# A change to a kernel

A Trainium2 kernel in Tile for eight cores. Each change is traced through the code before it is run; then its result is given, and at the end why.

## The inputs

From the reference program:

~~~python
D_MODEL = 2048
BATCH = 1
SEQ = 512
DEPTH = 1
RET_HEADS = 8
RET_QK_DIM = 128
RET_V_DIM = 128
RET_QK_WIDTH = RET_HEADS * RET_QK_DIM
RET_WIDTH = RET_HEADS * RET_V_DIM
CONV_WIDTH = D_MODEL // 2
CONV_GROUPS = 8
CONV_K = 3
CHUNK = 128
N_BRANCH = 2
ROPE_BASE = 10000.0
EPS = 1e-6
COL_SIZES = (RET_QK_WIDTH, RET_QK_WIDTH, RET_WIDTH, RET_WIDTH,
             CONV_WIDTH, CONV_WIDTH, CONV_WIDTH, CONV_WIDTH,
             N_BRANCH * D_MODEL)
COL_SPLITS = tuple(int(c) for c in np.cumsum(COL_SIZES)[:-1])
IN_COLS = int(sum(COL_SIZES))
BRANCH_WIDTH = RET_WIDTH
kernel_name = "hybrid_retention_shortconv_gated_block"
_drawn_inputs = setup_float32
def setup_float32(seed: int = 0) -> dict:
    key = jax.random.key(0)
    ks = jax.random.split(key, 12)
    f32 = jnp.float32
    x = jax.random.normal(ks[0], (BATCH, SEQ, D_MODEL), f32)
    norm_gain = 1.0 + 0.02 * jax.random.normal(ks[1], (DEPTH, D_MODEL), f32)
    w_in = jax.random.normal(ks[2], (DEPTH, D_MODEL, IN_COLS), f32) * D_MODEL ** -0.5
    base_logit = jnp.log(2.0 ** (5.0 + jnp.arange(RET_HEADS, dtype=f32)) - 1.0)
    decay_logit_fwd = base_logit[None] + 0.1 * jax.random.normal(ks[3], (DEPTH, RET_HEADS), f32)
    decay_logit_bwd = base_logit[None] + 0.1 * jax.random.normal(ks[4], (DEPTH, RET_HEADS), f32)
    ret_gn_gain = 1.0 + 0.02 * jax.random.normal(ks[5], (DEPTH, RET_WIDTH), f32)
    conv_w = jax.random.normal(ks[6], (DEPTH, CONV_K, CONV_WIDTH), f32) * CONV_K ** -0.5
    w_branch = jax.random.normal(ks[7], (DEPTH, N_BRANCH, BRANCH_WIDTH, D_MODEL), f32) * BRANCH_WIDTH ** -0.5
    w_out = jax.random.normal(ks[8], (DEPTH, D_MODEL, D_MODEL), f32) * D_MODEL ** -0.5
    final_gain = 1.0 + 0.02 * jax.random.normal(ks[9], (D_MODEL,), f32)
    return {"x": x, "norm_gain": norm_gain, "w_in": w_in,
            "decay_logit_fwd": decay_logit_fwd, "decay_logit_bwd": decay_logit_bwd,
            "ret_gn_gain": ret_gn_gain, "conv_w": conv_w, "w_branch": w_branch,
            "w_out": w_out, "final_gain": final_gain}
def setup_float32(seed=0):
    import zlib
    import numpy as np
    out = dict(_drawn_inputs(seed))
    spreads = {}
    factors = {'norm_gain': 3.16, 'ret_gn_gain': 8.0, 'final_gain': 2.784}
    for name, (base, spread) in spreads.items():
        noise = np.random.default_rng([zlib.crc32(name.encode()), seed]).standard_normal(out[name].shape)
        drawn = base * np.exp(spread * noise) if base else spread * noise
        out[name] = __import__('jax').numpy.asarray(drawn.astype(out[name].dtype))
    for name, factor in factors.items():
        out[name] = (out[name] * factor).astype(out[name].dtype)
    return out
def setup_inputs():
    return {k: jnp.asarray(v).astype(jnp.bfloat16) for k, v in setup_float32(0).items()}
~~~

## The kernel

This version passes the check below.

~~~python
import numpy as np
from concourse import bass, mybir
from concourse.libnrt import PhysicalAddress
from concourse.masks import make_identity
from concourse.replica_groups import get_dma_mask_from_physical, logical_to_physical_core_id
F32 = mybir.dt.float32
BF16 = mybir.dt.bfloat16
ACT = mybir.ActivationFunctionType
OP = mybir.AluOpType
AX = mybir.AxisListType
ENG = mybir.EngineType
S = 512
D = 2048
NK = 16
EPS = 1e-6
SET_LN_EXP = "natural_log_exp_and_others"
SET_TANH = "exp_and_others"
LOCAL = [0, 1, 2, 3, 4, 5]
SHARED = [6, 7, 8, 11, 12, 13, 9, 10, 14, 15]
NS1 = 6
KORDER = LOCAL + SHARED
TA = 384
TB = S - TA
def input_shard_spec():
    return {}
def _rope_tables():
    pos = np.arange(S, dtype=np.float32)
    inv = (np.float32(10000.0) ** (-np.arange(0, 128, 2, dtype=np.float32) / 128)).astype(np.float32)
    ang = inv[:, None] * pos[None, :]
    cos, sin = np.cos(ang), np.sin(ang)
    return (
        np.concatenate([cos, cos], 0).astype(np.float32),
        np.concatenate([-sin, sin], 0).astype(np.float32),
    )
def kernel(tc, ins, outs):
    nc = tc.nc
    out = outs[0]
    groups = [list(range(8))]
    x, w_in = ins["x"], ins["w_in"]
    cos_np, sin_np = _rope_tables()
    cos_d = nc.inline_tensor(cos_np, name="rope_cos")
    sin_d = nc.inline_tensor(sin_np, name="rope_sin")
    mm = nc.tensor.matmul
    act = nc.scalar.activation
    tt = nc.vector.tensor_tensor
    ts = nc.vector.tensor_scalar
    stt = nc.vector.scalar_tensor_tensor
    with (
        tc.sbuf_pool(name="big", bufs=1) as big,
        tc.sbuf_pool(name="wk", bufs=1) as wk,
        tc.psum_pool(name="ps", bufs=1) as ps,
    ):
        xs = [big.tile([128, 4, 256], BF16, name=f"xs{i}") for i in range(3)]
        rows = big.tile([128, 1024], BF16, name="rows")
        hL = {k: big.tile([128, S], BF16, name=f"hL{k}") for k in LOCAL}
        hs_own = [big.tile([128, n, 64], BF16, name=f"hs_own{n}") for n in (NS1, 10 - NS1)]
        hs_all = [big.tile([128, 8, n, 64], BF16, name=f"hs_all{n}") for n in (NS1, 10 - NS1)]
        rb_own = big.tile([128, 64], F32, name="rb_own")
        rb_all = big.tile([128, 8, 64], F32, name="rb_all")
        wA = [big.tile([128, 6, 128], BF16, name=f"wA{k}") for k in range(NK)]
        wB = [big.tile([128, 4, 2, 128], BF16, name=f"wB{k}") for k in range(4)]
        wm = [big.tile([128, 4, 2, 256], BF16, name=f"wm{k}", tag=f"wm{k}") for k in range(4)]
        wbr = [big.tile([128, 8, 256], BF16, name=f"wbr{i}") for i in range(2)]
        wo = big.tile([128, NK, 256], BF16, name="wo")
        br_all = [big.tile([128, 8, S], BF16, name=f"br_all{i}") for i in range(2)]
        mg_all = [big.tile([128, 8, 2, n], BF16, name=f"mg_all{i}") for i, n in enumerate((TA, TB))]
        fin_all = [big.tile([128, 8, 136], F32, name=f"fin_all{i}") for i in range(4)]
        xc = big.tile([128, 4, 256], BF16, name="xc")
        rb = rb_all[:].rearrange("p r t -> p (r t)")
        def b16(nm, n=S, tag=None):
            return wk.tile([128, n], BF16, name=nm, tag=tag or nm)
        def f32(nm, n=S, tag=None):
            return wk.tile([128, n], F32, name=nm, tag=tag or nm)
        bank_n = [0]
        def bank(i, dt=F32, n=S):
            bank_n[0] += 1
            return ps.tile([128, n], dt, name=f"b{i}_{bank_n[0]}", tag=f"b{i}")
        ident = b16("ident", 128)
        make_identity(nc, ident[:])
        def load_strip(i, c0, eng):
            eng.dma_start(out=xs[i][:], in_=x[0, :, c0 : c0 + 256].rearrange("(b p) d -> p b d", p=128))
        gsm = wk.tile([16, 128], BF16, name="gsm")
        load_strip(0, 0, nc.sync)
        nc.sync.dma_start(out=gsm[:], in_=ins["norm_gain"][0, :].rearrange("(k p) -> k p", p=128))
        pid = nc.partition_id()
        warm = b16("warm")
        nc.vector.memset(warm[:], 0.0)
        shared = [rb_all, *hs_all, *br_all, *mg_all, *fin_all]
        with (
            tc.collective(replica_groups=groups, shared_outs=[t[:] for t in shared], sems=11) as cc,
            tc.manual_schedule(engines={ENG.PE, ENG.Activation, ENG.DVE, ENG.Pool, ENG.SP}),
        ):
            def bcast(i, dst, src, pattern):
                inc = cc.remote_dma_broadcast_einops(dst[:], src[:], remote_sem=cc.sems[i], repeat=pattern)
                cc.wait_inc(cc.sems[i], inc, acquire=[dst[:]])
            def routes(arm):
                rank = arm.logical % 8
                phys = [logical_to_physical_core_id(arm.logical - rank + r, arm.node_id_4) for r in range(8)]
                return rank, PhysicalAddress.from_phys(phys[0]), [get_dma_mask_from_physical(p, phys[0]) for p in phys]
            def send_to_rank0(i, buf):
                for arm in tc.SwitchCoreId([ENG.Pool], n=128):
                    rank, to, masks = routes(arm)
                    if rank:
                        cc.remote_dma(
                            buf[:, rank, :],
                            buf[:, 0, :],
                            remote_sem=cc.sems[i],
                            pid=to.pnc,
                            routing_id=to.rid,
                            dma_engine_mask=masks[rank],
                        )
                    else:
                        cc.wait_inc(cc.sems[i], sum(m.bit_count() for m in masks[1:]), acquire=[buf[:, 1:8, :]])
            csm = wk.tile([4, 128], BF16, name="csm")
            def load_wA(k, eng, j0=0, j1=6):
                r = w_in[0, k * 128 : (k + 1) * 128, 0:8192].rearrange("p (j c) -> p j c", j=8)
                eng.dma_start(out=wA[k][:, j0:j1, :], in_=r[:, j0:j1, bass.ds(pid * 128, 128)])
            def load_wB(q, eng):
                r = w_in[0, q * 512 : (q + 1) * 512, 0:8192].rearrange("(k p) (j c) -> p k j c", p=128, j=8)
                for g in range(2):
                    eng.dma_start(out=wB[q][:, :, g, :], in_=r[:, :, 6 + g, bass.ds(pid * 128, 128)])
            own = x[0, bass.ds(pid * 64, 64), :]
            load_wA(0, nc.scalar, 0, 3)
            load_wA(0, nc.sync, 3, 6)
            for h in range(2):
                nc.scalar.dma_start(
                    out=rows[h * 64 : (h + 1) * 64, 384:1024], in_=own[:, 768 + h * 640 : 768 + (h + 1) * 640]
                )
            load_wA(1, nc.sync)
            load_strip(1, 256, nc.sync)
            load_wA(2, nc.sync)
            for h in range(2):
                nc.scalar.dma_start(
                    out=rows[h * 64 : (h + 1) * 64, 0:384], in_=own[:, h * 384 : (h + 1) * 384]
                )
            load_wA(3, nc.sync)
            load_strip(2, 512, nc.sync)
            load_wA(4, nc.sync)
            load_wA(5, nc.sync)
            lgt = wk.tile([128, 2], BF16, name="lgt")
            for i, nm in enumerate(("decay_logit_fwd", "decay_logit_bwd")):
                nc.gpsimd.dma_start(out=lgt[:, i : i + 1], in_=ins[nm][0:1, bass.ds(pid, 1)].broadcast_to([128, 1]))
            nc.gpsimd.dma_start(out=csm[0:3, :], in_=ins["conv_w"][0, :, bass.ds(pid * 128, 128)])
            nc.gpsimd.dma_start(out=csm[3:4, :], in_=ins["ret_gn_gain"][:, bass.ds(pid * 128, 128)])
            onesf = f32("onesf", 128)
            nc.gpsimd.memset(onesf[:], 1.0)
            ones = b16("ones", 128)
            nc.gpsimd.memset(ones[:], 1.0)
            eps = f32("eps", 1)
            nc.gpsimd.memset(eps[:], EPS)
            ub = b16("ub", S + 2)
            nc.gpsimd.memset(ub[:, 0:1], 0.0)
            nc.gpsimd.memset(ub[:, S + 1 : S + 2], 0.0)
            diff = f32("diff", 896)
            nc.gpsimd.iota(diff[:], [[1, 896]], base=-384, channel_multiplier=-1, allow_small_or_imprecise_dtypes=True)
            nc.scalar.preload_act_table_set(SET_LN_EXP)
            i2 = f32("i2", 64)
            tt(i2[:], ident[:, 0:64], ident[:, 64:128], OP.add)
            ident2 = b16("ident2", 128)
            ts(ident2[:], ident[:], 2.0, None, OP.mult)
            perm = b16("perm", 128)
            nc.vector.tensor_copy(perm[:, 0:64], ident[:, 64:128])
            nc.vector.tensor_copy(perm[:, 64:128], ident[:, 0:64])
            accA = [bank(2 + i) for i in range(6)]
            gT = f32("gT", 16)
            cT = f32("cT", 4)
            def rhs_of(k, r0=0, r1=8):
                if k in hL:
                    return hL[k][:, r0 * 64 : r1 * 64]
                n = SHARED.index(k)
                return hs_all[0][:, r0:r1, n, :] if n < NS1 else hs_all[1][:, r0:r1, n - NS1, :]
            def as_out(ap, k):
                return ap if k in hL else ap.rearrange("p (r t) -> p r t", t=64)
            def step_a(k, i0=0, i1=6):
                for i in range(i0, i1):
                    mm(
                        as_out(accA[i][:], k),
                        wA[k][:, i, :],
                        rhs_of(k),
                        start=k == KORDER[0],
                        stop=k == KORDER[-1],
                    )
            tpn = [0]
            def transp(k):
                si, off = k // 2, (k % 2) * 128
                tp = bank(tpn[0] % 2, BF16)
                tpn[0] += 1
                for b in range(4):
                    nc.tensor.transpose(tp[:, b * 128 : (b + 1) * 128], xs[si][:, b, off : off + 128], ident[:])
                ts(hL[k][:], tp[:], gT[:, k : k + 1], None, OP.mult)
            def warm_up(n):
                for _ in range(n):
                    mm(accA[5][:], warm[:, 0:128], warm[:], start=True, stop=True)
            warm_up(6)
            pt = bank(0, BF16, 16)
            nc.tensor.transpose(pt[:], gsm[:], ident[0:16, 0:16])
            tpn[0] += 1
            nc.vector.tensor_copy(gT[:], pt[:])
            transp(0)
            transp(1)
            warm_up(2)
            step_a(0)
            sp = bank(tpn[0] % 2, BF16, 640)
            tpn[0] += 1
            for i in range(5):
                nc.tensor.transpose(sp[:, i * 128 : (i + 1) * 128], rows[:, (3 + i) * 128 : (4 + i) * 128], ident[:])
            spv = sp[:].rearrange("p (i h t) -> p i h t", i=5, h=2)
            for p0, pn, part in ((0, 3, 0), (3, 2, 1)):
                for h in range(2):
                    tt(
                        hs_own[part][:, h * pn : (h + 1) * pn, :],
                        spv[:, p0 : p0 + pn, h, :],
                        gT[:, 6 + h * 5 + p0 : 6 + h * 5 + p0 + pn].unsqueeze(2).broadcast_to([128, pn, 64]),
                        OP.mult,
                    )
                bcast((0, 10)[part], hs_all[part], hs_own[part], "R p k t -> S p R k t")
            nc.gpsimd.memset(wA[6][0:1, 0, 0:2], 0.0)
            sqj = b16("sqj", 1024)
            ssq = f32("ssq", 1)
            act(sqj[:], rows[:], ACT.Square, accum_out=ssq[:])
            step_a(1, 0, 3)
            transp(2)
            transp(3)
            step_a(1, 3, 6)
            ssd = f32("ssd", 64)
            ts(ssd[:], i2[:], ssq[:], None, OP.mult)
            step_a(2)
            sb = bank(tpn[0] % 2, F32, 64)
            tpn[0] += 1
            mm(sb[:], onesf[:], ssd[:], start=True, stop=True)
            rbl = f32("rbl", 64)
            act(rbl[:], sb[:], ACT.Ln, scale=1.0 / D, bias=eps[:])
            act(rb_own[:], rbl[:], ACT.Exp, scale=-0.5)
            bcast(1, rb_all, rb_own, "R p t -> S p R t")
            step_a(3)
            transp(4)
            transp(5)
            step_a(4)
            step_a(5)
            pt2 = bank(tpn[0] % 2, BF16, 4)
            nc.tensor.transpose(pt2[:], csm[:], ident[0:4, 0:4])
            ts(cT[:], pt2[:], 0.5, None, OP.mult)
            cos, sin = f32("cos"), f32("sin")
            fgain = b16("fgain", 256)
            for k in SHARED[:6]:
                load_wA(k, nc.sync)
            nc.sync.dma_start(out=cos[:], in_=cos_d[:, :])
            nc.sync.dma_start(out=sin[:], in_=sin_d[:, :])
            for k in SHARED[6:]:
                load_wA(k, nc.sync)
            for q in range(4):
                load_wB(q, nc.sync)
            for q in range(4):
                r = w_in[0, q * 512 : (q + 1) * 512, 8192:12288].rearrange("(k p) (b d) -> p k b d", p=128, b=2)
                for b in range(2):
                    nc.sync.dma_start(out=wm[q][:, :, b, :], in_=r[:, :, b, bass.ds(pid * 256, 256)])
            for b in (1, 0):
                nc.sync.dma_start(
                    out=wbr[b][:],
                    in_=ins["w_branch"][0, b].rearrange("(k p) d -> p k d", p=128)[:, :, bass.ds(pid * 256, 256)],
                )
            nc.sync.dma_start(
                out=wo[:], in_=ins["w_out"][0].rearrange("(k p) d -> p k d", p=128)[:, :, bass.ds(pid * 256, 256)]
            )
            nc.sync.dma_start(
                out=xc[:], in_=x[0].rearrange("(b p) d -> p b d", p=128)[:, :, bass.ds(pid * 256, 256)]
            )
            nc.sync.dma_start(
                out=fgain[:], in_=ins["final_gain"][bass.ds(pid * 256, 256)].unsqueeze(0).broadcast_to([128, 256])
            )
            lgf = f32("lgf", 2)
            t_a = f32("t_a", 2)
            act(t_a[:], lgt[:], ACT.Abs)
            act(t_a[:], t_a[:], ACT.Exp, scale=-1.0)
            act(t_a[:], t_a[:], ACT.Ln, bias=1.0)
            ts(lgf[:], lgt[:], 0.0, None, OP.min)
            tt(lgf[:], lgf[:], t_a[:], OP.subtract)
            nlgb = f32("nlgb", 1)
            ts(nlgb[:], lgf[:, 1:2], -1.0, None, OP.mult)
            dec = f32("dec", 896)
            ts(dec[:], diff[:], 0.0, lgf[:, 0:1], OP.max, OP.mult)
            ts(diff[:], diff[:], 0.0, nlgb[:], OP.min, OP.mult)
            tt(dec[:], dec[:], diff[:], OP.add)
            act(dec[:], dec[:], ACT.Exp)
            ts(dec[:], dec[:], 128.0 ** -0.5, None, OP.mult)
            nc.scalar.preload_act_table_set(SET_TANH)
            rb2 = f32("rb2")
            tt(rb2[:], rb, rb, OP.mult)
            tt(cos[:], cos[:], rb, OP.mult)
            tt(sin[:], sin[:], rb, OP.mult)
            for t in range(4):
                nc.vector.memset(fin_all[t][:], 0.0)
            for k in SHARED:
                step_a(k)
            aq, ak, av, agr, acb, acc_c = accA
            qa, ka, tq, tk, vT = b16("qa"), b16("ka"), b16("tq"), b16("tk"), b16("vT")
            ccn, cbn, gcn, grn = b16("ccn"), b16("cbn"), b16("gcn"), b16("grn")
            act(ka[:], ak[:], ACT.Copy)
            tt(tk[:], ak[:], cos[:], OP.mult)
            act(qa[:], aq[:], ACT.Copy)
            tt(tq[:], aq[:], cos[:], OP.mult)
            tt(vT[:], av[:], rb, OP.mult)
            tt(grn[:], agr[:], rb, OP.mult)
            tgr = f32("tgr", tag="diff")
            act(tgr[:], grn[:], ACT.Tanh, scale=0.5)
            def step_b(acc, g, k0, k1):
                for n in range(k0, k1):
                    k = KORDER[n]
                    mm(as_out(acc[:], k), wB[k // 4][:, k % 4, g, :], rhs_of(k), start=n == 0, stop=n == NK - 1)
            acx = bank(0)
            step_b(acx, 0, 0, 9)
            rk = bank(1)
            mm(rk[:], perm[:], ka[:], start=True, stop=True)
            rq = bank(3)
            mm(rq[:], perm[:], qa[:], start=True, stop=True)
            kr, qr = b16("kr"), b16("qr")
            tt(kr[:], rk[:], sin[:], OP.mult)
            tt(kr[:], kr[:], tk[:], OP.add)
            tt(qr[:], rq[:], sin[:], OP.mult)
            tt(qr[:], qr[:], tq[:], OP.add)
            tt(ccn[:], acc_c[:], rb2[:], OP.mult)
            step_b(acx, 0, 9, NK)
            vp = bank(2, BF16)
            for b in range(4):
                nc.tensor.transpose(vp[:, b * 128 : (b + 1) * 128], vT[:, b * 128 : (b + 1) * 128], ident[:])
            vt = b16("vt")
            act(vt[:], vp[:], ACT.Copy)
            ats = []
            for jb in range(4):
                sc = bank([4, 1, 3, 2][jb])
                mm(sc[:], kr[:, jb * 128 : (jb + 1) * 128], qr[:], start=True, stop=True)
                at = b16(f"at{jb}", tag=["qa", "ka", "tq", "tk"][jb])
                tt(at[:], sc[:], dec[:, 384 - 128 * jb : 896 - 128 * jb], OP.mult)
                ats.append(at)
            gconv = bank(5)
            step_b(gconv, 1, 0, 9)
            ob = bank(4)
            for jb in range(4):
                mm(ob[:], vt[:, jb * 128 : (jb + 1) * 128], ats[jb][:], start=jb == 0, stop=jb == 3)
            step_b(gconv, 1, 9, NK)
            ms = bank(0)
            tt(ub[:, 1 : S + 1], acx[:], ccn[:], OP.mult)
            cv = f32("cv")
            act(cv[:], ub[:, 0:S], ACT.Copy, scale=cT[:, 0:1])
            stt(grn[:], tgr[:], 1.0, grn[:], OP.add, OP.mult)
            ts(grn[:], grn[:], cT[:, 3:4], None, OP.mult)
            osq = b16("osq")
            act(osq[:], ob[:], ACT.Square)
            og, bret = b16("og"), b16("bret")
            tt(og[:], ob[:], grn[:], OP.mult)
            stt(cv[:], ub[:, 1 : S + 1], cT[:, 1:2], cv[:], OP.mult, OP.add)
            stt(cv[:], ub[:, 2 : S + 2], cT[:, 2:3], cv[:], OP.mult, OP.add)
            tt(cbn[:], acb[:], rb, OP.mult)
            tt(cbn[:], cbn[:], cv[:], OP.mult)
            tgc = f32("tgc", tag="cv")
            tt(gcn[:], gconv[:], rb, OP.mult)
            act(tgc[:], gcn[:], ACT.Tanh, scale=0.5)
            nc.scalar.preload_act_table_set(SET_LN_EXP)
            mm(ms[:], ones[:], osq[:], start=True, stop=True)
            orr = f32("orr", tag="diff")
            act(orr[:], ms[:], ACT.Ln, scale=1.0 / 128, bias=eps[:])
            act(orr[:], orr[:], ACT.Exp, scale=-0.5)
            nc.scalar.preload_act_table_set(SET_TANH)
            stt(gcn[:], tgc[:], 1.0, gcn[:], OP.add, OP.mult)
            bconv = b16("bconv")
            tt(bconv[:], cbn[:], gcn[:], OP.mult)
            bcast(2, br_all[1], bconv, "R p f -> S p R f")
            tt(bret[:], og[:], orr[:], OP.mult)
            bcast(3, br_all[0], bret, "R p f -> S p R f")
            RNG = [(0, 6), (6, 8)]
            gates = {}
            def gate(h, dt, br, bk):
                r0, r1 = RNG[h]
                n = (r1 - r0) * 64
                acc = bank(bk, F32, n)
                for i, k in enumerate(KORDER):
                    mm(
                        as_out(acc[:], k),
                        wm[k // 4][:, k % 4, br, dt * 128 : (dt + 1) * 128],
                        rhs_of(k, r0, r1),
                        start=i == 0,
                        stop=i == NK - 1,
                    )
                gn = wk.tile([128, n], BF16, name=f"gn{h}{dt}{br}", tag=f"gn{h}")
                tt(gn[:], acc[:], rb[:, r0 * 64 : r1 * 64], OP.mult)
                gs = wk.tile([128, n], F32, name=f"gs{h}{dt}{br}")
                act(gs[:], gn[:], ACT.Tanh, scale=0.5)
                gates[h, dt, br] = gs
            def up(h, bks):
                r0, r1 = RNG[h]
                n = (r1 - r0) * 64
                mg = wk.tile([128, 2, n], BF16, name=f"mg{h}")
                us = {}
                for i, (br, dt) in enumerate([(1, 0), (1, 1), (0, 0), (0, 1)]):
                    acc = bank(bks[i], F32, n)
                    for k in range(8):
                        mm(
                            acc[:],
                            wbr[br][:, k, dt * 128 : (dt + 1) * 128],
                            br_all[br][:, k, r0 * 64 : r1 * 64],
                            start=k == 0,
                            stop=k == 7,
                        )
                    u = wk.tile([128, n], BF16, name=f"u{h}{br}{dt}")
                    stt(u[:], gates[h, dt, br][:], 1.0, acc[:], OP.add, OP.mult)
                    us[br, dt] = u
                    if br == 0:
                        tt(mg[:, dt, :], us[0, dt][:], us[1, dt][:], OP.add)
                bcast(4 + h, mg_all[h], mg, "R p t f -> S p R t f")
            def fin(t, bks):
                h, tl = (0, t) if t < 3 else (1, 0)
                pay = fin_all[t][:, 0, :]
                w = 256 // len(bks)
                for c, bk in enumerate(bks):
                    cols = slice(c * w, (c + 1) * w)
                    acc = bank(bk, F32, w)
                    if t == 3:
                        mm(acc[:], ident2[:], xc[:, t, cols], start=True, stop=False)
                    for k in range(NK):
                        mm(
                            acc[:],
                            mg_all[h][:, k // 2, k % 2, tl * 128 : (tl + 1) * 128],
                            wo[:, k, cols],
                            start=k == 0 and t < 3,
                            stop=k == NK - 1,
                        )
                    sqy = b16(f"sqy{t}{c}", w)
                    if t < 3:
                        y = f32(f"y{t}", 256, tag=f"y{t % 2}")
                        stt(y[:], acc[:], 0.5, xc[:, t, :], OP.mult, OP.add)
                        act(sqy[:], y[:], ACT.Square, accum_out=pay[:, 128:129])
                        tt(pay[:, 0:128].bitcast(BF16), y[:], fgain[:], OP.mult)
                    else:
                        act(sqy[:], acc[:], ACT.Square, scale=0.5, accum_out=pay[:, 128 + c : 129 + c])
                        stt(pay[:, 0:128].bitcast(BF16)[:, cols], acc[:], 0.5, fgain[:, cols], OP.mult, OP.mult)
                send_to_rank0(6 + t, fin_all[t])
            def store(t):
                ot = big.tile([128, 8, 256], BF16, name=f"ot{t}", tag=f"wm{t}")
                st = f32(f"st{t}", 1)
                nc.vector.tensor_reduce(st[:], fin_all[t][:, :, 128:130], axis=AX.XY, op=OP.add)
                act(st[:], st[:], ACT.Ln, scale=1.0 / D, bias=eps[:])
                act(st[:], st[:], ACT.Exp, scale=-0.5)
                v = fin_all[t][:].bitcast(BF16)[:, :, 0:256]
                o = out[0, t * 128 : (t + 1) * 128, :].rearrange("p (r f) -> p r f", r=8)
                for r in (slice(0, 4), slice(4, 8)):
                    ts(ot[:, r, :], v[:, r, :], st[:], None, OP.mult)
                for arm in tc.SwitchCoreId([ENG.SP], n=128):
                    if arm.logical % 8 == 0:
                        for r in (slice(0, 4), slice(4, 8)):
                            nc.sync.dma_start(out=o[:, r, :], in_=ot[:, r, :])
            gate(0, 0, 1, 1)
            gate(0, 1, 1, 2)
            gate(0, 0, 0, 3)
            gate(0, 1, 0, 5)
            up(0, [6, 7, 4, 0])
            gate(1, 0, 1, 1)
            gate(1, 1, 1, 2)
            gate(1, 0, 0, 3)
            gate(1, 1, 0, 5)
            nc.scalar.preload_act_table_set(SET_LN_EXP)
            up(1, [6, 7, 4, 0])
            fin(0, [1])
            fin(1, [2])
            store(0)
            fin(2, [3])
            store(1)
            fin(3, [5, 6])
            store(2)
            store(3)
~~~

## The check

Each version is built for the chip and then run in the instruction-level simulator with its race detector on. The run must end, and the outputs must be finite and agree with the reference within bounds. A version can fail by a data race, a semaphore race, a deadlock, NaN or inf, wrong values, a read of memory that it has not written, or a refusal by the build. The simulator fills memory that was never written with NaN and refuses most reads of bytes that still belong to an earlier tile. Tile gives a tile its slot at its first write; tiles of one tag take their slots in the order in which the code first writes them, while other ready work may be reordered; a deadlock over slots is found when the kernel is built.

## Change 1, to the kernel above

~~~diff
--- before.py
+++ after.py
@@ -16,8 +16,8 @@
 SET_LN_EXP = "natural_log_exp_and_others"
 SET_TANH = "exp_and_others"
 LOCAL = [0, 1, 2, 3, 4, 5]
-SHARED = [6, 7, 8, 11, 12, 13, 9, 10, 14, 15]
-NS1 = 6
+SHARED = [6, 11, 7, 8, 12, 13, 9, 10, 14, 15]
+PIECES = [(0, 1), (1, 3), (3, 5)]
 KORDER = LOCAL + SHARED
 TA = 384
 TB = S - TA
@@ -53,8 +53,8 @@
         xs = [big.tile([128, 4, 256], BF16, name=f"xs{i}") for i in range(3)]
         rows = big.tile([128, 1024], BF16, name="rows")
         hL = {k: big.tile([128, S], BF16, name=f"hL{k}") for k in LOCAL}
-        hs_own = [big.tile([128, n, 64], BF16, name=f"hs_own{n}") for n in (NS1, 10 - NS1)]
-        hs_all = [big.tile([128, 8, n, 64], BF16, name=f"hs_all{n}") for n in (NS1, 10 - NS1)]
+        hs_own = [big.tile([128, 2 * (PIECES[n][1] - PIECES[n][0]), 64], BF16, name=f"hs_own{n}") for n in range(3)]
+        hs_all = [big.tile([128, 8, 2 * (PIECES[n][1] - PIECES[n][0]), 64], BF16, name=f"hs_all{n}") for n in range(3)]
         rb_own = big.tile([128, 64], F32, name="rb_own")
         rb_all = big.tile([128, 8, 64], F32, name="rb_all")
         wA = [big.tile([128, 6, 128], BF16, name=f"wA{k}") for k in range(NK)]
@@ -64,7 +64,7 @@
         wo = big.tile([128, NK, 256], BF16, name="wo")
         br_all = [big.tile([128, 8, S], BF16, name=f"br_all{i}") for i in range(2)]
         mg_all = [big.tile([128, 8, 2, n], BF16, name=f"mg_all{i}") for i, n in enumerate((TA, TB))]
-        fin_all = [big.tile([128, 8, 136], F32, name=f"fin_all{i}") for i in range(4)]
+        fin_all = [big.tile([128, 8, n], F32, name=f"fin_all{i}") for i, n in enumerate((136, 136, 136, 68, 68))]
         xc = big.tile([128, 4, 256], BF16, name="xc")
         rb = rb_all[:].rearrange("p r t -> p (r t)")
         def b16(nm, n=S, tag=None):
@@ -87,7 +87,7 @@
         nc.vector.memset(warm[:], 0.0)
         shared = [rb_all, *hs_all, *br_all, *mg_all, *fin_all]
         with (
-            tc.collective(replica_groups=groups, shared_outs=[t[:] for t in shared], sems=11) as cc,
+            tc.collective(replica_groups=groups, shared_outs=[t[:] for t in shared], sems=13) as cc,
             tc.manual_schedule(engines={ENG.PE, ENG.Activation, ENG.DVE, ENG.Pool, ENG.SP}),
         ):
             def bcast(i, dst, src, pattern):
@@ -129,12 +129,10 @@
             load_wA(1, nc.sync)
             load_strip(1, 256, nc.sync)
             load_wA(2, nc.sync)
-            for h in range(2):
-                nc.scalar.dma_start(
-                    out=rows[h * 64 : (h + 1) * 64, 0:384], in_=own[:, h * 384 : (h + 1) * 384]
-                )
             load_wA(3, nc.sync)
             load_strip(2, 512, nc.sync)
+            for h in range(2):
+                nc.sync.dma_start(out=rows[h * 64 : (h + 1) * 64, 0:384], in_=own[:, h * 384 : (h + 1) * 384])
             load_wA(4, nc.sync)
             load_wA(5, nc.sync)
             lgt = wk.tile([128, 2], BF16, name="lgt")
@@ -158,9 +156,6 @@
             tt(i2[:], ident[:, 0:64], ident[:, 64:128], OP.add)
             ident2 = b16("ident2", 128)
             ts(ident2[:], ident[:], 2.0, None, OP.mult)
-            perm = b16("perm", 128)
-            nc.vector.tensor_copy(perm[:, 0:64], ident[:, 64:128])
-            nc.vector.tensor_copy(perm[:, 64:128], ident[:, 0:64])
             accA = [bank(2 + i) for i in range(6)]
             gT = f32("gT", 16)
             cT = f32("cT", 4)
@@ -168,11 +163,22 @@
                 if k in hL:
                     return hL[k][:, r0 * 64 : r1 * 64]
                 n = SHARED.index(k)
-                return hs_all[0][:, r0:r1, n, :] if n < NS1 else hs_all[1][:, r0:r1, n - NS1, :]
+                part = next(i for i, (a, b) in enumerate(PIECES) if n < 2 * b)
+                return hs_all[part][:, r0:r1, n - 2 * PIECES[part][0], :]
             def as_out(ap, k):
                 return ap if k in hL else ap.rearrange("p (r t) -> p r t", t=64)
             def step_a(k, i0=0, i1=6):
                 for i in range(i0, i1):
+                    if i == 2:
+                        for b in range(4):
+                            mm(
+                                accA[2][:, b * 128 : (b + 1) * 128],
+                                rhs_of(k, 2 * b, 2 * b + 2),
+                                wA[k][:, 2, :],
+                                start=k == KORDER[0],
+                                stop=k == KORDER[-1],
+                            )
+                        continue
                     mm(
                         as_out(accA[i][:], k),
                         wA[k][:, i, :],
@@ -188,9 +194,9 @@
                 for b in range(4):
                     nc.tensor.transpose(tp[:, b * 128 : (b + 1) * 128], xs[si][:, b, off : off + 128], ident[:])
                 ts(hL[k][:], tp[:], gT[:, k : k + 1], None, OP.mult)
-            def warm_up(n):
+            def warm_up(n, w=S):
                 for _ in range(n):
-                    mm(accA[5][:], warm[:, 0:128], warm[:], start=True, stop=True)
+                    mm(accA[5][:, 0:w], warm[:, 0:128], warm[:, 0:w], start=True, stop=True)
             warm_up(6)
             pt = bank(0, BF16, 16)
             nc.tensor.transpose(pt[:], gsm[:], ident[0:16, 0:16])
@@ -198,33 +204,48 @@
             nc.vector.tensor_copy(gT[:], pt[:])
             transp(0)
             transp(1)
-            warm_up(2)
+            warm_up(1, 256)
             step_a(0)
             sp = bank(tpn[0] % 2, BF16, 640)
             tpn[0] += 1
             for i in range(5):
                 nc.tensor.transpose(sp[:, i * 128 : (i + 1) * 128], rows[:, (3 + i) * 128 : (4 + i) * 128], ident[:])
             spv = sp[:].rearrange("p (i h t) -> p i h t", i=5, h=2)
-            for p0, pn, part in ((0, 3, 0), (3, 2, 1)):
+            for part, (p0, p1) in enumerate(PIECES):
+                pn = p1 - p0
                 for h in range(2):
                     tt(
                         hs_own[part][:, h * pn : (h + 1) * pn, :],
-                        spv[:, p0 : p0 + pn, h, :],
-                        gT[:, 6 + h * 5 + p0 : 6 + h * 5 + p0 + pn].unsqueeze(2).broadcast_to([128, pn, 64]),
+                        spv[:, p0:p1, h, :],
+                        gT[:, 6 + h * 5 + p0 : 6 + h * 5 + p1].unsqueeze(2).broadcast_to([128, pn, 64]),
                         OP.mult,
                     )
-                bcast((0, 10)[part], hs_all[part], hs_own[part], "R p k t -> S p R k t")
-            nc.gpsimd.memset(wA[6][0:1, 0, 0:2], 0.0)
+            pieces = "R p k t -> S p R k t"
+            bcast(0, hs_all[0], hs_own[0], pieces)
+            for k in (6, 11):
+                nc.gpsimd.memset(wA[k][0:1, 0, 0:2], 0.0)
+            hold = wk.tile([1, 2], BF16, name="hold")
+            nc.gpsimd.tensor_copy(hold[:], wA[4][0:1, 0, 0:2])
+            bcast(10, hs_all[1], hs_own[1], pieces)
+            for k in (7, 8):
+                nc.gpsimd.memset(wA[k][0:1, 0, 0:2], 0.0)
+            nc.gpsimd.tensor_copy(hold[:], wA[6][0:1, 0, 0:2])
+            bcast(11, hs_all[2], hs_own[2], pieces)
+            step_a(1, 0, 5)
+            transp(2)
+            transp(3)
+            step_a(1, 5, 6)
+            step_a(2)
+            step_a(3, 0, 5)
+            transp(4)
+            transp(5)
+            step_a(3, 5, 6)
             sqj = b16("sqj", 1024)
             ssq = f32("ssq", 1)
             act(sqj[:], rows[:], ACT.Square, accum_out=ssq[:])
-            step_a(1, 0, 3)
-            transp(2)
-            transp(3)
-            step_a(1, 3, 6)
             ssd = f32("ssd", 64)
             ts(ssd[:], i2[:], ssq[:], None, OP.mult)
-            step_a(2)
+            step_a(4)
             sb = bank(tpn[0] % 2, F32, 64)
             tpn[0] += 1
             mm(sb[:], onesf[:], ssd[:], start=True, stop=True)
@@ -232,10 +253,6 @@
             act(rbl[:], sb[:], ACT.Ln, scale=1.0 / D, bias=eps[:])
             act(rb_own[:], rbl[:], ACT.Exp, scale=-0.5)
             bcast(1, rb_all, rb_own, "R p t -> S p R t")
-            step_a(3)
-            transp(4)
-            transp(5)
-            step_a(4)
             step_a(5)
             pt2 = bank(tpn[0] % 2, BF16, 4)
             nc.tensor.transpose(pt2[:], csm[:], ident[0:4, 0:4])
@@ -286,20 +303,26 @@
             nc.scalar.preload_act_table_set(SET_TANH)
             rb2 = f32("rb2")
             tt(rb2[:], rb, rb, OP.mult)
+            cosk, sink = f32("cosk"), f32("sink")
+            tt(cosk[:], cos[:], rb2[:], OP.mult)
+            tt(sink[:], sin[:], rb2[:], OP.mult)
             tt(cos[:], cos[:], rb, OP.mult)
             tt(sin[:], sin[:], rb, OP.mult)
-            for t in range(4):
+            for t in range(5):
                 nc.vector.memset(fin_all[t][:], 0.0)
             for k in SHARED:
                 step_a(k)
             aq, ak, av, agr, acb, acc_c = accA
-            qa, ka, tq, tk, vT = b16("qa"), b16("ka"), b16("tq"), b16("tk"), b16("vT")
+            qa, ka, tq, tk, vt = b16("qa"), b16("ka"), b16("tq"), b16("tk"), b16("vt")
             ccn, cbn, gcn, grn = b16("ccn"), b16("cbn"), b16("gcn"), b16("grn")
-            act(ka[:], ak[:], ACT.Copy)
-            tt(tk[:], ak[:], cos[:], OP.mult)
-            act(qa[:], aq[:], ACT.Copy)
+            HALVES = ((0, 64), (64, 0))
+            for o, i in HALVES:
+                act(ka[o : o + 64, :], ak[i : i + 64, :], ACT.Copy)
+            tt(tk[:], ak[:], cosk[:], OP.mult)
+            for o, i in HALVES:
+                act(qa[o : o + 64, :], aq[i : i + 64, :], ACT.Copy)
             tt(tq[:], aq[:], cos[:], OP.mult)
-            tt(vT[:], av[:], rb, OP.mult)
+            act(vt[:], av[:], ACT.Copy)
             tt(grn[:], agr[:], rb, OP.mult)
             tgr = f32("tgr", tag="diff")
             act(tgr[:], grn[:], ACT.Tanh, scale=0.5)
@@ -309,22 +332,13 @@
                     mm(as_out(acc[:], k), wB[k // 4][:, k % 4, g, :], rhs_of(k), start=n == 0, stop=n == NK - 1)
             acx = bank(0)
             step_b(acx, 0, 0, 9)
-            rk = bank(1)
-            mm(rk[:], perm[:], ka[:], start=True, stop=True)
-            rq = bank(3)
-            mm(rq[:], perm[:], qa[:], start=True, stop=True)
             kr, qr = b16("kr"), b16("qr")
-            tt(kr[:], rk[:], sin[:], OP.mult)
+            tt(kr[:], ka[:], sink[:], OP.mult)
             tt(kr[:], kr[:], tk[:], OP.add)
-            tt(qr[:], rq[:], sin[:], OP.mult)
+            tt(qr[:], qa[:], sin[:], OP.mult)
             tt(qr[:], qr[:], tq[:], OP.add)
             tt(ccn[:], acc_c[:], rb2[:], OP.mult)
             step_b(acx, 0, 9, NK)
-            vp = bank(2, BF16)
-            for b in range(4):
-                nc.tensor.transpose(vp[:, b * 128 : (b + 1) * 128], vT[:, b * 128 : (b + 1) * 128], ident[:])
-            vt = b16("vt")
-            act(vt[:], vp[:], ACT.Copy)
             ats = []
             for jb in range(4):
                 sc = bank([4, 1, 3, 2][jb])
@@ -407,46 +421,61 @@
                     if br == 0:
                         tt(mg[:, dt, :], us[0, dt][:], us[1, dt][:], OP.add)
                 bcast(4 + h, mg_all[h], mg, "R p t f -> S p R t f")
-            def fin(t, bks):
+            def project(acc, t, cols):
                 h, tl = (0, t) if t < 3 else (1, 0)
+                if t == 3:
+                    mm(acc[:], ident2[:], xc[:, t, cols], start=True, stop=False)
+                for k in range(NK):
+                    mm(
+                        acc[:],
+                        mg_all[h][:, k // 2, k % 2, tl * 128 : (tl + 1) * 128],
+                        wo[:, k, cols],
+                        start=k == 0 and t < 3,
+                        stop=k == NK - 1,
+                    )
+            def fin(t, bk):
                 pay = fin_all[t][:, 0, :]
-                w = 256 // len(bks)
-                for c, bk in enumerate(bks):
-                    cols = slice(c * w, (c + 1) * w)
-                    acc = bank(bk, F32, w)
-                    if t == 3:
-                        mm(acc[:], ident2[:], xc[:, t, cols], start=True, stop=False)
-                    for k in range(NK):
-                        mm(
-                            acc[:],
-                            mg_all[h][:, k // 2, k % 2, tl * 128 : (tl + 1) * 128],
-                            wo[:, k, cols],
-                            start=k == 0 and t < 3,
-                            stop=k == NK - 1,
-                        )
-                    sqy = b16(f"sqy{t}{c}", w)
-                    if t < 3:
-                        y = f32(f"y{t}", 256, tag=f"y{t % 2}")
-                        stt(y[:], acc[:], 0.5, xc[:, t, :], OP.mult, OP.add)
-                        act(sqy[:], y[:], ACT.Square, accum_out=pay[:, 128:129])
-                        tt(pay[:, 0:128].bitcast(BF16), y[:], fgain[:], OP.mult)
-                    else:
-                        act(sqy[:], acc[:], ACT.Square, scale=0.5, accum_out=pay[:, 128 + c : 129 + c])
-                        stt(pay[:, 0:128].bitcast(BF16)[:, cols], acc[:], 0.5, fgain[:, cols], OP.mult, OP.mult)
+                acc = bank(bk, F32, 256)
+                project(acc, t, slice(0, 256))
+                sqy = b16(f"sqy{t}", 256, tag="sqy")
+                y = f32(f"y{t}", 256, tag=f"y{t % 2}")
+                stt(y[:], acc[:], 0.5, xc[:, t, :], OP.mult, OP.add)
+                act(sqy[:], y[:], ACT.Square, accum_out=pay[:, 128:129])
+                tt(pay[:, 0:128].bitcast(BF16), y[:], fgain[:], OP.mult)
                 send_to_rank0(6 + t, fin_all[t])
+            def fin_half(c, bk):
+                cols = slice(c * 128, (c + 1) * 128)
+                pay = fin_all[3 + c][:, 0, :]
+                acc = bank(bk, F32, 128)
+                project(acc, 3, cols)
+                sqy = b16(f"sqy3{c}", 128, tag="sqy")
+                act(sqy[:], acc[:], ACT.Square, scale=0.5, accum_out=pay[:, 64:65])
+                stt(pay[:, 0:64].bitcast(BF16), acc[:], 0.5, fgain[:, cols], OP.mult, OP.mult)
+                send_to_rank0((9, 12)[c], fin_all[3 + c])
+            sts, ots = {}, {}
+            def stat(t):
+                st = sts[t] = f32(f"st{t}", 1)
+                if t < 3:
+                    nc.vector.tensor_reduce(st[:], fin_all[t][:, :, 128], axis=AX.X, op=OP.add)
+                else:
+                    s2 = f32("s2", 8)
+                    tt(s2[:], fin_all[3][:, :, 64], fin_all[4][:, :, 64], OP.add)
+                    nc.vector.tensor_reduce(st[:], s2[:], axis=AX.X, op=OP.add)
+                act(st[:], st[:], ACT.Ln, scale=1.0 / D, bias=eps[:])
+                act(st[:], st[:], ACT.Exp, scale=-0.5)
             def store(t):
                 ot = big.tile([128, 8, 256], BF16, name=f"ot{t}", tag=f"wm{t}")
-                st = f32(f"st{t}", 1)
-                nc.vector.tensor_reduce(st[:], fin_all[t][:, :, 128:130], axis=AX.XY, op=OP.add)
-                act(st[:], st[:], ACT.Ln, scale=1.0 / D, bias=eps[:])
-                act(st[:], st[:], ACT.Exp, scale=-0.5)
-                v = fin_all[t][:].bitcast(BF16)[:, :, 0:256]
                 o = out[0, t * 128 : (t + 1) * 128, :].rearrange("p (r f) -> p r f", r=8)
-                for r in (slice(0, 4), slice(4, 8)):
-                    ts(ot[:, r, :], v[:, r, :], st[:], None, OP.mult)
+                bufs = [fin_all[t]] if t < 3 else fin_all[3:5]
+                w = 256 // len(bufs)
+                splits = (slice(0, 4), slice(4, 8))
+                for r in splits:
+                    for c, buf in enumerate(bufs):
+                        v = buf[:].bitcast(BF16)[:, r, 0:w]
+                        ts(ot[:, r, c * w : (c + 1) * w], v, sts[t][:], None, OP.mult)
                 for arm in tc.SwitchCoreId([ENG.SP], n=128):
                     if arm.logical % 8 == 0:
-                        for r in (slice(0, 4), slice(4, 8)):
+                        for r in splits:
                             nc.sync.dma_start(out=o[:, r, :], in_=ot[:, r, :])
             gate(0, 0, 1, 1)
             gate(0, 1, 1, 2)
@@ -459,11 +488,16 @@
             gate(1, 1, 0, 5)
             nc.scalar.preload_act_table_set(SET_LN_EXP)
             up(1, [6, 7, 4, 0])
-            fin(0, [1])
-            fin(1, [2])
+            fin(0, 1)
+            fin(1, 2)
+            stat(0)
             store(0)
-            fin(2, [3])
+            fin(2, 3)
+            fin_half(0, 5)
+            stat(1)
+            fin_half(1, 6)
             store(1)
-            fin(3, [5, 6])
+            stat(2)
             store(2)
+            stat(3)
             store(3)
~~~

### Trace

1. The diff, in order.
 - `SHARED`, `PIECES`: order of shared k-tiles, three pieces of 2, 4 and 4 tiles.
 - `hs_own`, `hs_all`: three buffers each. `fin_all`: five, widths 136 ×3 and 68 ×2. `sems=13`.
 - `rows[:, 0:384]` loads move to `nc.sync`. `perm` goes.
 - `rhs_of` uses `PIECES`. `step_a` for i == 2 issues four matmuls into column blocks of `accA[2]` (tag b4), operands swapped.
 - `warm_up` gains a width.
 - Broadcasts use semaphores 0, 10, 11; Pool gets memsets on `wA[6,11,7,8]` and copies into `hold`. Local steps are reordered.
 - `cosk`, `sink` are new; `ka`, `qa` are copied with halves swapped; `vt` comes straight from `av`; banks `rk`, `rq`, `vp` go.
 - `fin`, `fin_half`, `stat`, `store` split tile 3; semaphores 9 and 12.

2. Shared index. With `spv[:, p0:p1, h, :]`, slot `h*pn + (i-p0)` holds tile 6+5h+i. Piece 0: tiles 6, 11. Piece 1 (i=1,2): 7, 8, 12, 13. Piece 2: 9, 10, 14, 15. This is `SHARED` exactly. `rhs_of(11)`: n=1, part 0, slot 1. `rhs_of(7)`: n=2, `2 < 2` false, part 1, slot 0. `rhs_of(15)`: n=9, part 2, slot 3. The indices close.

3. Pool holds. Could `nc.gpsimd.tensor_copy(hold[:], wA[6][0:1, 0, 0:2])` wait on a load that waits on Pool? `load_wA(k, nc.sync)` for k=6 is written later in the code, so the copy reads the two zeros of the memset, written bytes, and the load follows the copy. The `wA[4]` copy waits for an earlier SP load, which waits on nothing from Pool. No cycle, no unwritten read.

4. `rows` on SP. The five transposes read columns 384 to 1023, loaded on the scalar queue. `Square` reads all 1024 after both loads in program order. Closed.

5. V accumulation. The new lines are

`accA[2][:, b * 128 : (b + 1) * 128], rhs_of(k, 2 * b, 2 * b + 2), wA[k][:, 2, :], start=k == KORDER[0]`.

Shapes: stationary [128 d, 128 tokens], moving [128 d, 128 channels], output [tokens, channels]. That is the layout the `ob` matmul takes as `vt` blocks, so the product is right in form. The four blocks are 512 fp32 columns, 2048 bytes: one bank, all quadrants.

 Question: what does `start` do four times in one bank? The Trainium skill's PSUM page states that a `first_mm` matmul clears the written-bits of the whole 2 KiB bank on the quadrants it writes, whichever bytes it writes, leaving data in place.

 By hand, k=0 (`KORDER[0]`):
 - b=0: bits cleared, columns 0–127 written, bits set there.
 - b=1: whole bank cleared, columns 128–255 written and set. Bits 0–127 are now clear.
 - b=2: cleared again; only 256–383 set.
 - b=3: cleared again; only 384–511 set.

 k=1, `start` false:
 - b=0: bits clear, so it overwrites. The k=0 partial sum of tokens 0–127 is lost.
 - b=1 and b=2: the same.
 - b=3: bits set, so it adds.

 From k=2 through k=15 all bits are set and every block adds. No other matmul writes bank 4 in between: `transp` and the other temporary tiles use banks 0 and 1, and `warm_up` uses `accA[5]`, bank 7.

 So V for tokens 0–383 is the sum over k=1..15 only; tokens 384–511 get all 16. It is the case the skill describes of groups open together in one bank, each with `first_mm`.

6. Size of that error. One of 16 equal-variance contraction tiles is missing, so V differs by about sqrt(1/16) = 25 % of its norm for three quarters of the tokens. Values stay finite. The later `orr` normalisation rescales each token's head output but cannot restore the missing direction, and decay attention mixes the faulty tokens into the others. `ret_gn_gain` has its factor 8.0, so the retention branch is a sizeable part of the sum. The exact bounds are not printed, but an error of this kind is far above bf16 rounding.

7. Moved `rb`. V loses its `rb` factor; K gains one through `cosk = cos*rb2` and `sink = sin*rb2`, computed before `cos` and `sin` are scaled in place. Score row j multiplies v_j, so rb_j moved to key j is the same product. `tt(kr[:], ka[:], sink[:], OP.mult)` uses swapped halves, as `perm` produced. Closed.

8. Half swaps. `act(ka[o : o + 64, :], ak[i : i + 64, :], ACT.Copy)` reads PSUM and writes bf16 SBUF, starts 0 and 64, both written before `kr` reads. The Trainium skill does not say that an ACTIVATE's input and output must start on the same partition; whether the builder accepts the shift is not shown, and no printed line forbids it.

9. Tags. `at0` takes tag `qa` after the last read of `qa` in `tt(qr[:], qa[:], sin[:], OP.mult)`; `at1` takes `ka` likewise. `sc` for jb=0 takes bank 4 after `act(vt[:], av[:], ACT.Copy)`; jb=1 takes bank 1, idle since the temporaries. No cycle.

10. Tail. `fin_half(c)` sends `fin_all[3+c]` on semaphores 9 and 12; `fin` uses 6, 7, 8; broadcasts use 0, 1, 2, 3, 4, 5, 10, 11. All thirteen are distinct. 128 bf16 fill 64 floats, the statistic sits at 64, and width 68 holds both. `stat(3)` adds both halves' column 64 over eight ranks. All five buffers are zeroed by `for t in range(5)`, and other ranks take Ln of at least eps. `store(3)` runs w=128 with two buffers into `ot` halves. Closed.

11. Space. New `cosk` and `sink` are 4 KiB per partition, against removals of `perm` (256 B), `vT` (1 KiB) and separate `sqy` tiles. The sum is near 201 KiB against roughly 208 usable, a margin above 5 KiB.

12. Weighing. Orders, semaphores, tags and the tail close. The four `start` matmuls in one bank lose the k=0 term of V in three of four blocks on every schedule, because TensorE writes in issue order. No race or NaN precedes it. The remaining doubts are the builder's view of the shifted ACT copies and whether the bounds are wide. The forecast is finite, wrong values.

Verdict before the run: it gives wrong values (chance of passing: 10 in 100).

### Result

The version was refused by the build.

~~~text
AssertionError: matmul: the stationary operand (lhsT) lowers to [[1024, 128], [128, 2], [1, 64]], which must be a [K, M] pattern with exactly one free dimension (got 3 dims including the partition dim); slice or rearrange lhsT so its free dims merge (the compiler back end: "RHS AP can only have one free dimension")
~~~

## Trying a fix

The message refuses a stationary operand with two free dims. A row of 1024 is `hs_all[0]`: 8 ranks × 2 tiles × 64 tokens. In it `rhs_of(k, 2 * b, 2 * b + 2)` picks one tile of two ranks, so 64 adjacent tokens at a rank step of 2 × 64 = 128, which cannot merge. The change's `mm` for `i == 2` set this off by making that operand stationary. Local tiles from `hL` are contiguous; all ten shared tiles fail alike. A repair needs contiguous 128-token blocks. A DVE copy of each shared tile into [128, 512] supplies them without altering the broadcasts, and tags `qa`, `ka`, `tq`, `tk` are still unused then. The same statement holds the `start` fault of step 5, which the refusal hid, so `start` goes to block 0 of `KORDER[0]` only.

~~~diff
--- before.py
+++ after.py
@@ -171,10 +171,15 @@
                 for i in range(i0, i1):
                     if i == 2:
+                        if k in hL:
+                            hv = hL[k]
+                        else:
+                            hv = b16(f"hv{k}", tag=["qa", "ka", "tq", "tk"][SHARED.index(k) % 4])
+                            nc.vector.tensor_copy(as_out(hv[:], k), rhs_of(k))
                         for b in range(4):
                             mm(
                                 accA[2][:, b * 128 : (b + 1) * 128],
-                                rhs_of(k, 2 * b, 2 * b + 2),
+                                hv[:, b * 128 : (b + 1) * 128],
                                 wA[k][:, 2, :],
-                                start=k == KORDER[0],
+                                start=k == KORDER[0] and b == 0,
                                 stop=k == KORDER[-1],
                             )
~~~

Each stationary block is now 128 adjacent columns, one free dim. The one `start` clears bank 4 on all quadrants; the other three blocks overwrite at k=0 and add later. The copies use existing slots, so no space is added. Each reused slot waits only for matmuls four shared tiles back, and no earlier DVE work waits for these matmuls, so no cycle forms. The remaining risks are the partition-shifted ACT copies of step 8 and a fault that the refusal hid. Chance of passing: 80 in 100.

The patched version stopped with an error in the simulator.

~~~text
concourse.bass_interp.WorkerFailure: Worker process crashed during simulation: 1 (exit code 1), 2 (exit code 1), 3 (exit code 1), 4 (exit code 1), 5 (exit code 1), 6 (exit code 1), 7 (exit code 1), 8 (exit code 1)
Worker 1 raised RuntimeError: I-532: start=False matmul into b4_3_217 outside an open accumulation group in that PSUM bank (none started, already stopped, or the data belongs to another group): missing start=True?
(The other workers' errors are in this exception's `raised`, and on stderr.)
~~~

### A second try, on top of the first

The run shows that the first fault is gone: the copies build. The first patch fell short in grouping the four V blocks. Tile `b4_3_217` is `accA[2]`, tag `b4`. The message objects to a `start=False` matmul outside an open group and does not name the block. The printed `stop=k == KORDER[-1]` closes the bank's group at block 0 of tile 15, and block 1 then adds with the group stopped; this is the likely site. If groups are kept by address, the `b == 0` patch would offend already at k=0, where blocks 1 to 3 were never started. A repair must open and close one group over all 512 columns. Matmuls of the zero tile `warm` do both: one starts the bank before k=0, one stops it after tile 15, and all V matmuls between only add.

~~~diff
--- before.py
+++ after.py
@@ -176,4 +176,6 @@
                             hv = b16(f"hv{k}", tag=["qa", "ka", "tq", "tk"][SHARED.index(k) % 4])
                             nc.vector.tensor_copy(as_out(hv[:], k), rhs_of(k))
+                        if k == KORDER[0]:
+                            mm(accA[2][:], warm[:, 0:128], warm[:], start=True, stop=False)
                         for b in range(4):
                             mm(
@@ -181,7 +183,9 @@
                                 hv[:, b * 128 : (b + 1) * 128],
                                 wA[k][:, 2, :],
-                                start=k == KORDER[0] and b == 0,
-                                stop=k == KORDER[-1],
+                                start=False,
+                                stop=False,
                             )
+                        if k == KORDER[-1]:
+                            mm(accA[2][:], warm[:, 0:128], warm[:], start=False, stop=True)
                         continue
                     mm(
~~~

The opening matmul writes zeros and sets the bits of all 512 columns on four quadrants, so every block of all 16 tiles adds, and the k=0 term of V stays. The closing matmul adds zero and stops every column, whether groups are kept by bank or by address. No buffer is added, since `warm` keeps its zeros. What remains open is the code that the error kept from completing: the shifted ACT copies, the tail and the rounding of the moved `rb`. Chance of passing: 84 in 100.

The patched version passed the check.

The pass confirms the copies and the grouping together; the patched version did not run on a chip. For the check the patch cures the refusal and keeps V token-major, giving up V's direct reads of the shared tiles for ten DVE copies and two zero matmuls. "A repair must open and close one group over all 512 columns" is too strong: `start` on the first block and `stop` on the last was not tried. "A repair needs contiguous 128-token blocks" is too strong as well: the message asks for one free dimension, which a slice of one rank's 64 tokens has, and eight such blocks were not tried.

## Why change 1 failed

A matmul's stationary operand may have one free dimension only, a rule that the build's message states. Before the change these lines were safe because `rhs_of` supplied the moving operand alone, with a slice of `wA`, `wB` or `wm` stationary.

Two rules on grouping follow. The Trainium skill's PSUM page has a matmul with `first_mm` clear the written-bits of its whole bank on the quadrants it writes, so the change's four `start` matmuls would lose the k=0 sums of three blocks. The simulator adds, as the message of the second run puts it for the matmuls of this kernel, that a `start=False` matmul needs an open group in its bank. By the same page `last_mm` has no observable effect on hardware, and a matmul without `first_mm` overwrites where the bits are clear. So the objection of the second run was the checker's alone, whichever block met it: with `start` on block 0 only, the sums come out right by the page's rules. The closing zero matmul of the second try only satisfies the checker; the copies of the first try cure the refusal, and the opening zero matmul, which holds the only `start` left, keeps the k=0 sums.

On a chip. The build refuses this version, so no program exists and nothing reaches a chip.

The trace in hindsight. Step 5 went wrong at "Shapes: stationary [128 d, 128 tokens] … so the product is right in form." It counted elements and never wrote out the access pattern of the swapped operand, though step 2 had already resolved the slots of `hs_all`.

The refusal comes before any value, so the wrong-values forecast could not be met first. The clearing that step 5 found agrees with the PSUM page, but no run tested it: each patch changed those flags. Step 5 looked at `start` and passed over `stop`, which stood on all four blocks as well.

Step 8 left the half-shifted ACT copies open; the patched version keeps them and passes the check. Step 12 named only those copies and the bounds as doubts, and so missed the build's view of lhsT.

To carry over. When a change swaps a matmul's operands, write out the new stationary operand's steps and counts for every buffer it may come from: its free dims must merge into one, even where the same view was accepted as the moving operand. When it also splits one output into blocks of a bank, follow both `start` and `stop` over the whole bank.
